# A change to a kernel

A Trainium2 kernel in Tile for eight cores. Each change is traced through the code before it is run; then its result is given, and at the end why.

## The inputs

From the reference program:

~~~python
D_MODEL = 1024
BATCH = 1
SEQ = 256
DEPTH = 4
GRID_W = 64
CTX_LEN = 256
N_MIXERS = 3
N_MLA_LAYERS = (DEPTH + 2) // 3
N_NA_LAYERS = (DEPTH + 1) // 3
N_SWA_LAYERS = DEPTH // 3
D_FF = -(-8 * D_MODEL // (3 * 256)) * 256
NORM_EPS = 1e-6
ROPE_THETA = 10000.0
NEG_INF = -1e30
Q_BLOCK = 128
MLA_HEADS = D_MODEL // 128
MLA_Q_LORA = D_MODEL // 4
MLA_KV_LORA = D_MODEL // 4
MLA_NOPE = 128
MLA_ROPE = 64
MLA_V = 128
NA_HEADS = D_MODEL // 64
NA_HEAD_DIM = 64
NA_WIN_ROWS = 8
NA_WIN_COLS = 16
SWA_HEADS = D_MODEL // 64
SWA_KV_HEADS = SWA_HEADS // 8
SWA_HEAD_DIM = 64
SWA_WINDOW = 128
SWA_BLOCK = 128
kernel_name = "hybrid_mla_na_swa_dit_trunk"
_drawn_inputs = setup_float32
def setup_float32(seed: int = 0) -> dict:
    key = jax.random.key(0)
    keys = iter(jax.random.split(key, 32))
    D = D_MODEL
    def normal(shape, std=1.0):
        return jax.random.normal(next(keys), shape, jnp.float32) * std
    def weight(shape, fan_in, gain=1.0):
        return normal(shape, gain * fan_in ** -0.5)
    def norm_gain(shape):
        return 1.0 + normal(shape, 0.05)
    return {
        "x": normal((BATCH, SEQ, D)),
        "c": normal((BATCH, D)),
        "ctx": normal((BATCH, CTX_LEN, D)),
        "c_ctx": normal((D,)),
        "w_mod": weight((DEPTH, D, 6 * D), D, 0.5),
        "b_mod": normal((DEPTH, 6 * D), 0.02),
        "g_pre_mix": norm_gain((DEPTH, D)),
        "g_post_mix": norm_gain((DEPTH, D)),
        "g_pre_ffn": norm_gain((DEPTH, D)),
        "g_post_ffn": norm_gain((DEPTH, D)),
        "w_ffn_in": weight((DEPTH, D, 2 * D_FF), D),
        "w_ffn_out": weight((DEPTH, D_FF, D), D_FF),
        "mla_w_in": weight((N_MLA_LAYERS, D, MLA_Q_LORA + MLA_KV_LORA + MLA_ROPE), D),
        "mla_g_q": norm_gain((N_MLA_LAYERS, MLA_Q_LORA)),
        "mla_w_uq": weight((N_MLA_LAYERS, MLA_Q_LORA, MLA_HEADS * (MLA_NOPE + MLA_ROPE)), MLA_Q_LORA),
        "mla_g_kv": norm_gain((N_MLA_LAYERS, MLA_KV_LORA)),
        "mla_w_ukv": weight((N_MLA_LAYERS, MLA_KV_LORA, MLA_HEADS * (MLA_NOPE + MLA_V)), MLA_KV_LORA),
        "mla_w_o": weight((N_MLA_LAYERS, MLA_HEADS * MLA_V, D), MLA_HEADS * MLA_V),
        "na_w_qkv": weight((N_NA_LAYERS, D, 3 * NA_HEADS * NA_HEAD_DIM), D),
        "na_rpb": normal((N_NA_LAYERS, NA_HEADS, 2 * NA_WIN_ROWS - 1, 2 * NA_WIN_COLS - 1), 0.1),
        "na_w_o": weight((N_NA_LAYERS, NA_HEADS * NA_HEAD_DIM, D), NA_HEADS * NA_HEAD_DIM),
        "swa_w_qkv": weight((N_SWA_LAYERS, D, (SWA_HEADS + 2 * SWA_KV_HEADS) * SWA_HEAD_DIM), D),
        "swa_sink": normal((N_SWA_LAYERS, SWA_HEADS), 0.5),
        "swa_w_o": weight((N_SWA_LAYERS, SWA_HEADS * SWA_HEAD_DIM, D), SWA_HEADS * SWA_HEAD_DIM),
    }
def setup_float32(seed=0):
    import zlib
    import numpy as np
    out = dict(_drawn_inputs(seed))
    spreads = {}
    factors = {'mla_g_q': 6.902, 'na_rpb': 8.0, 'swa_sink': 24.796}
    for name, (base, spread) in spreads.items():
        noise = np.random.default_rng([zlib.crc32(name.encode()), seed]).standard_normal(out[name].shape)
        drawn = base * np.exp(spread * noise) if base else spread * noise
        out[name] = jnp.asarray(drawn.astype(out[name].dtype))
    for name, factor in factors.items():
        out[name] = (out[name] * factor).astype(out[name].dtype)
    return out
def setup_inputs():
    return {k: jnp.asarray(v).astype(jnp.bfloat16) for k, v in setup_float32(0).items()}
~~~

## The kernel

This version passes the check below.

~~~python
import numpy as np
import ml_dtypes
import concourse.bass as bass
import concourse.tile as tile
from concourse import mybir
BF = mybir.dt.bfloat16
F32 = mybir.dt.float32
AF = mybir.ActivationFunctionType
OP = mybir.AluOpType
AX = mybir.AxisListType
GROUP = [list(range(8))]
ALL = ("core_a", "core_b", "hbm")
EPS = 1e-6
NEG = -1e30
T = 32
FF = 352
def input_shard_spec():
    return {
        "x": (None, ALL, None),
        "ctx": (None, ALL, None),
        "w_ffn_out": (None, ALL, None),
        "mla_w_uq": (None, None, ALL),
        "mla_w_ukv": (None, None, ALL),
        "na_rpb": (None, ALL, None, None),
        "swa_sink": (None, ALL),
    }
def _tables():
    t = np.arange(256)
    inv = 10000.0 ** (-np.arange(16, dtype=np.float64) / 16)
    ang = np.concatenate([(t // 64)[:, None] * inv, (t % 64)[:, None] * inv], axis=-1)
    cos, sin = np.cos(ang).T, np.sin(ang).T
    c2 = np.concatenate([cos, cos], 0)
    s2 = np.concatenate([-sin, sin], 0)
    p = np.arange(128)
    ident = np.eye(128)
    ones = np.ones((128, 128))
    pdup = ((p[:, None] % 64) == (p[None, :] % 64)).astype(np.float64)
    flip = ((p[:, None] // 64 == p[None, :] // 64) & (p[:, None] % 64 == 63 - p[None, :] % 64)).astype(np.float64)
    q = p[:, None]
    k = p[None, :]
    m0 = np.where(k <= q, 0.0, NEG)
    m1 = np.where(k >= q, 0.0, NEG)
    qc = 63 - (p % 64)
    cs = np.clip(qc - 8, 0, 48)
    kc = np.arange(64)
    nam = np.where((kc[None, :] >= cs[:, None]) & (kc[None, :] < cs[:, None] + 16), 0.0, NEG)
    first = np.concatenate([ident, ones, pdup], 1)
    rest = np.concatenate(
        [flip, np.concatenate([c2, s2], 0), np.concatenate([c2, c2], 0), np.concatenate([s2, s2], 0), m0, m1, nam], 1
    )
    ctxcs = np.zeros((128, 256))
    ctxcs[0:64] = 1.0
    cspe = np.concatenate([np.concatenate([c2, s2], 0), ctxcs], 1)
    bf = lambda a: np.ascontiguousarray(a.astype(ml_dtypes.bfloat16))
    return bf(first), bf(rest), bf(cspe)
def kernel(tc, ins, outs):
    nc = tc.nc
    first_np, rest_np, cspe_np = _tables()
    first_d = nc.inline_tensor(first_np, name="tab_first")
    rest_d = nc.inline_tensor(rest_np, name="tab_rest")
    cspe_d = nc.inline_tensor(cspe_np, name="tab_cspe")
    pid = nc.sync.partition_id()
    kv = pid // 4
    nc.scalar.preload_act_table_set("natural_log_exp_and_others")
    from contextlib import ExitStack
    with ExitStack() as es:
        cst = es.enter_context(tc.sbuf_pool(name="cst", bufs=1))
        wmp = es.enter_context(tc.sbuf_pool(name="wmp", bufs=3))
        wfp = es.enter_context(tc.sbuf_pool(name="wfp", bufs=2))
        wop = es.enter_context(tc.sbuf_pool(name="wop", bufs=2))
        wap = es.enter_context(tc.sbuf_pool(name="wap", bufs=1))
        act = es.enter_context(tc.sbuf_pool(name="act", bufs=2))
        big = es.enter_context(tc.psum_pool(name="big", bufs=6))
        stp = es.enter_context(tc.psum_pool(name="stp", bufs=1))
        paced = []
        def dma(out, in_, depth=2):
            d = nc.sync.dma_start(out=out, in_=in_)
            if len(paced) >= depth:
                tc.add_manual_dep(
                    d.ins,
                    paced[-depth].ins.name,
                    mybir.DependencyInfo(mybir.DependencyClass.Sync, mybir.DependencyReason.DATA),
                    reason="pace",
                )
            paced.append(d)
        qdma = nc.scalar.dma_start
        def c_tile(shape, dt, name):
            return cst.tile(shape, dt, name=name, tag=name)
        def a_tile(shape, dt, tag, bufs=None):
            if bufs is None:
                return act.tile(shape, dt, name=tag, tag=tag)
            return act.tile(shape, dt, name=tag, tag=tag, bufs=bufs)
        def bank(dt=F32):
            return big.tile([128, 512] if dt == F32 else [128, 1024], dt, name="bank", tag="bank")
        sm0 = c_tile([16, 128], BF, "sm0")
        sm1 = c_tile([34, 128], BF, "sm1")
        sm2 = c_tile([126, 128], BF, "sm2")
        rows = lambda nm: ins[nm][:, :].rearrange("l (k p) -> (l k) p", p=128)
        qdma(out=sm0[0:8, :], in_=rows("c"))
        qdma(out=sm0[8:16, :], in_=ins["c_ctx"][:].rearrange("(k p) -> k p", p=128))
        tf = c_tile([128, 384], BF, "tf")
        qdma(out=tf[:], in_=first_d[:, :])
        dma(out=sm1[0:2, :], in_=ins["b_mod"][0, 0:2048].rearrange("(m n) -> m n", m=2)[:, bass.ds(pid * 128, 128)], depth=8)
        xin = {"c": c_tile([32, 1024], BF, "xin_c"), "x": c_tile([32, 1024], BF, "xin_x")}
        qdma(out=xin["c"][:], in_=ins["ctx"][0, :, :])
        qdma(out=sm1[2:34, :], in_=rows("g_pre_mix"))
        qdma(out=xin["x"][:], in_=ins["x"][0, :, :])
        ident, ones, pdup = tf[:, 0:128], tf[:, 128:256], tf[:, 256:384]
        wm0 = wmp.tile([128, 8, 2, 128], BF, name="wmod", tag="wmod")
        src0 = ins["w_mod"][0, :, :].rearrange("(k p) n -> p k n", p=128)
        for m in range(2):
            dma(out=wm0[:, :, m, :], in_=src0[:, :, bass.ds(pid * 128 + m * 1024, 128)], depth=8)
        def load_bias():
            for a, nm in enumerate(["mla_g_q", "mla_g_kv"]):
                dma(out=sm2[22 + a * 4 : 26 + a * 4, :], in_=rows(nm), depth=8)
            for a, nm in enumerate(["g_post_mix", "g_pre_ffn", "g_post_ffn"]):
                dma(out=sm2[30 + a * 32 : 62 + a * 32, :], in_=rows(nm), depth=8)
            dma(out=sm2[0:4, :], in_=ins["b_mod"][0, 2048:6144].rearrange("(r m p) -> r m p", m=4, p=128)[bass.ds(pid, 1), :, :].rearrange("r m p -> (r m) p"), depth=8)
            for l in range(1, 4):
                dma(out=sm2[l * 6 - 2 : l * 6 + 4, :], in_=ins["b_mod"][l, :].rearrange("(r m p) -> r m p", m=6, p=128)[bass.ds(pid, 1), :, :].rearrange("r m p -> (r m) p"), depth=8)
        wmod = {}
        def load_wmod(i):
            src = ins["w_mod"][i, :, :].rearrange("(k p) n -> p k n", p=128)
            wmod[i] = []
            base, wid = (2048, 256) if i == 0 else (0, 384)
            for h in range(2):
                w = wmp.tile([128, 8, wid], BF, name="wmod", tag="wmod")
                for kk in range(2):
                    dma(
                        out=w[:, kk * 4 : kk * 4 + 4, :],
                        in_=src[:, kk * 4 : kk * 4 + 4, bass.ds(pid * (2 * wid) + base + h * wid, wid)],
                        depth=4 if i == 0 else 2,
                    )
                wmod[i].append(w)
        tr = c_tile([128, 1216], BF, "tr")
        cs_own = c_tile([128, 2, T], BF, "cs_own")
        mla = []
        def load_wo(src, dp=2):
            w = wop.tile([128, 8, 1024], BF, name="wo", tag="wo")
            src = src.rearrange("(k p) n -> p k n", p=128)
            for kk in range(4):
                dma(out=w[:, kk * 2 : kk * 2 + 2, :], in_=src[:, kk * 2 : kk * 2 + 2, :], depth=dp)
            return w
        def load_mla(j):
            d = {}
            dp = 4 if j == 0 else 2
            d["win"] = wap.tile([128, 8, 576], BF, name="mwin", tag="mwin")
            wsrc = ins["mla_w_in"][j, :, :].rearrange("(k p) n -> p k n", p=128)
            for kk in range(4):
                dma(out=d["win"][:, kk * 2 : kk * 2 + 2, :], in_=wsrc[:, kk * 2 : kk * 2 + 2, :], depth=3 if j == 0 else dp)
            if j == 0:
                load_bias()
                dma(out=cs_own[:], in_=cspe_d[:, :].rearrange("p (s n) -> p s n", s=2)[:, :, bass.ds(pid * T, T)], depth=8)
            d["uq"] = wap.tile([128, 2, 256], BF, name="muq", tag="muq")
            dma(out=d["uq"][:, :, 0:192], in_=ins["mla_w_uq"][j, :, :].rearrange("(k p) n -> p k n", p=128), depth=dp)
            d["ukv"] = wap.tile([128, 2, 256], BF, name="mukv", tag="mukv")
            dma(out=d["ukv"][:], in_=ins["mla_w_ukv"][j, :, :].rearrange("(k p) n -> p k n", p=128), depth=dp)
            if j == 0:
                dma(out=tr[:], in_=rest_d[:, :], depth=dp)
                d["wo"] = load_wo(ins["mla_w_o"][j, :, :], dp)
            d["wpe"] = wap.tile([128, 8, 128], BF, name="mwpe", tag="mwpe")
            mla.append(d)
        def derive_mla(j):
            d = mla[j]
            cp = nc.vector.tensor_copy if j else nc.scalar.copy
            cp(d["wpe"][:, :, 0:64], d["win"][:, :, 512:576])
            cp(d["wpe"][:, :, 64:96], d["win"][:, :, 544:576])
            cp(d["wpe"][:, :, 96:128], d["win"][:, :, 512:544])
        def derive_uq(j):
            d = mla[j]
            nc.vector.tensor_copy(d["uq"][:, :, 192:224], d["uq"][:, :, 160:192])
            nc.vector.tensor_copy(d["uq"][:, :, 224:256], d["uq"][:, :, 128:160])
        ffn = []
        def load_ffn(i):
            dp = 3 if i == 0 else 2
            w = wfp.tile([128, 8, 2, FF], BF, name="fin", tag="fin")
            src = ins["w_ffn_in"][i, :, :].rearrange("(k p) (g n) -> p k g n", p=128, g=2)
            for g in range(2):
                for kk in range(2):
                    dma(out=w[:, kk * 4 : kk * 4 + 4, g, :], in_=src[:, kk * 4 : kk * 4 + 4, g, bass.ds(pid * FF, FF)], depth=dp)
            wo = wfp.tile([128, 3, 1024], BF, name="fout", tag="fout")
            for kk in range(2):
                dma(out=wo[:, kk, :], in_=ins["w_ffn_out"][i, kk * 128 : kk * 128 + 128, :], depth=dp)
            dma(out=wo[0:96, 2, :], in_=ins["w_ffn_out"][i, 256:352, :], depth=dp)
            ffn.append((w, wo))
        load_mla(0)
        load_wmod(0)
        flip = tr[:, 0:128]
        csx = tr[:, 128:384]
        c2t = tr[:, 384:640]
        s2t = tr[:, 640:896]
        m0, m1 = tr[:, 896:1024], tr[:, 1024:1152]
        nam = tr[:, 1152:1216]
        csc = c_tile([128, 1], F32, "csc")
        nc.vector.memset(csc[0:64, :], 1.0)
        nc.vector.memset(csc[64:128, :], 0.0)
        epsb = c_tile([128, 1], F32, "epsb")
        nc.vector.memset(epsb[:], EPS)
        load_ffn(0)
        load_wmod(1)
        naw = c_tile([128, 8, 3, 128], BF, "naw")
        nsrc = ins["na_w_qkv"][0, :, :].rearrange("(k p) (j n) -> p k j n", p=128, j=3)
        for j in range(3):
            for kk in range(2):
                dma(out=naw[:, kk * 4 : kk * 4 + 4, j, :], in_=nsrc[:, kk * 4 : kk * 4 + 4, j, bass.ds(pid * 128, 128)])
        nawo = load_wo(ins["na_w_o"][0, :, :])
        braw = c_tile([128, 2, 2, 256], BF, "braw")
        rpb = ins["na_rpb"]
        for h in range(2):
            for qr in range(4):
                src = bass.AP(rpb[:].tensor, h * 465 + (7 - qr) * 31 - 48, [[1, 64], [31, 4], [1, 64]])
                a = qr % 2
                dma(out=braw[a * 64 : a * 64 + 64, h, qr // 2, :].rearrange("p (r c) -> p r c", r=4), in_=src)
        load_ffn(1)
        load_wmod(2)
        sww = c_tile([128, 8, 4, 128], BF, "sww")
        swv = c_tile([128, 8, 64], BF, "swv")
        ssrc = ins["swa_w_qkv"][0, :, :].rearrange("(k p) n -> p k n", p=128)
        dma(out=sww[:, :, 0, :], in_=ssrc[:, :, bass.ds(pid * 128, 128)])
        dma(out=sww[:, :, 2, 0:64], in_=ssrc[:, :, bass.ds(kv * 64 + 1024, 64)])
        dma(out=swv[:], in_=ssrc[:, :, bass.ds(kv * 64 + 1152, 64)])
        swo = load_wo(ins["swa_w_o"][0, :, :])
        sinkr = c_tile([128, 2], BF, "sinkr")
        dma(out=sinkr[:], in_=ins["swa_sink"][:, :].partition_broadcast(128) if False else bass.AP(ins["swa_sink"][:].tensor, 0, [[0, 128], [1, 2]]))
        load_ffn(2)
        load_wmod(3)
        load_mla(1)
        mla[1]["wo"] = load_wo(ins["mla_w_o"][1, :, :])
        load_ffn(3)
        bias = c_tile([128, 2, 2, 256], BF, "bias")
        sinkp = c_tile([128, 2], F32, "sinkp")
        nsink = c_tile([128, 2], F32, "nsink")
        def derive_na():
            for h in range(2):
                for qt in range(2):
                    v = lambda t: t[:, h, qt, :].rearrange("p (r c) -> p r c", r=4)
                    nc.vector.scalar_tensor_tensor(
                        out=v(bias), in0=v(braw), scalar=8.0, in1=nam.unsqueeze(1).broadcast_to([128, 4, 64]), op0=OP.mult, op1=OP.add
                    )
        def derive_swa():
            qv = sww[:, :, 0, :].rearrange("p k (h s d) -> p k h s d", h=2, s=2)
            qs = sww[:, :, 1, :].rearrange("p k (h s d) -> p k h s d", h=2, s=2)
            for s in range(2):
                for h in range(2):
                    nc.vector.tensor_copy(qs[:, :, h, s, :], qv[:, :, h, 1 - s, :])
            nc.vector.tensor_copy(sww[:, :, 2, 64:128], sww[:, :, 2, 0:64])
            for h in range(2):
                for s in range(2):
                    nc.vector.tensor_copy(
                        sww[:, :, 3, h * 64 + s * 32 : h * 64 + s * 32 + 32], sww[:, :, 2, (1 - s) * 32 : (1 - s) * 32 + 32]
                    )
            nc.vector.tensor_copy(sinkp[:], sinkr[:])
            nc.vector.tensor_scalar(out=nsink[:], in0=sinkr[:], scalar1=-1.0, scalar2=None, op0=OP.mult)
        ps = bank(BF)
        nc.tensor.transpose(ps[:, 0:16], sm0[:, :], ident[0:16, 0:16])
        smT0 = c_tile([128, 16], F32, "smT0")
        nc.vector.tensor_copy(smT0[:], ps[:, 0:16])
        esc = c_tile([128, 16], F32, "esc")
        nc.scalar.activation(esc[:], smT0[:], AF.Exp, scale=-1.0)
        nc.vector.tensor_scalar(out=esc[:], in0=esc[:], scalar1=1e18, scalar2=1.0, op0=OP.min, op1=OP.add)
        nc.vector.reciprocal(esc[:], esc[:])
        sc = c_tile([128, 8, 2], BF, "sc")
        nc.vector.tensor_tensor(
            out=sc[:].rearrange("p k s -> p s k"),
            in0=esc[:].rearrange("p (s k) -> p s k", s=2),
            in1=smT0[:].rearrange("p (s k) -> p s k", s=2),
            op=OP.mult,
        )
        res = {}
        for n in "cx":
            res[n] = c_tile([128, 8, T], F32, f"res_{n}")
        def tokens_in(n):
            psx = bank(BF)
            for k in range(8):
                nc.tensor.transpose(psx[:, k * 32 : k * 32 + 32], xin[n][:, k * 128 : k * 128 + 128], ident[0:32, 0:32])
            nc.vector.tensor_copy(res[n][:].rearrange("p k t -> p (k t)"), psx[:, 0:256])
        smT1 = c_tile([128, 34], F32, "smT1")
        ps = bank(BF)
        nc.tensor.transpose(ps[:, 0:34], sm1[:, :], ident[0:34, 0:34])
        nc.vector.tensor_copy(smT1[:], ps[:, 0:34])
        smT2 = c_tile([128, 126], F32, "smT2")
        def small2():
            ps = bank(BF)
            nc.tensor.transpose(ps[:, 0:126], sm2[:, :], ident[0:126, 0:126])
            nc.vector.tensor_copy(smT2[:], ps[:, 0:126])
        def gain(a, i):
            c0 = 2 if a == 0 else 30 + (a - 1) * 32
            return (smT1 if a == 0 else smT2)[:, c0 + i * 8 : c0 + i * 8 + 8]
        vec = [None] * 4
        stb = stp.tile([128, 512], F32, name="st", tag="st")
        stx = {"x": stb[:, 0:256], "c": stb[:, 256:512]}
        idle = stp.tile([128, 512], F32, name="idle", tag="idle")
        def warm(us):
            for _ in range(int(us / 0.107)):
                nc.tensor.matmul(idle[:, 0:256], ident, tf[:, 0:256], start=True, stop=True)
        def mod_part(i, part, ws, bsrc, cols, nm):
            ps = bank()[:, 0 : nm * 2]
            for m in range(nm):
                for k in range(8):
                    nc.tensor.matmul(ps[:, m * 2 : m * 2 + 2], ws(k, m), sc[:, k, :], start=k == 0, stop=k == 7)
            mt = a_tile([128, 6, 2], F32, "modtx")
            nc.vector.tensor_tensor(
                out=mt[:, 0:nm, :],
                in0=ps.rearrange("p (m s) -> p m s", s=2),
                in1=bsrc[:, cols : cols + nm].unsqueeze(2).broadcast_to([128, nm, 2]),
                op=OP.add,
            )
            M = c_tile([128, 8, nm * 2], F32, f"mods{i}{part}")
            with tc.collective(replica_groups=GROUP, shared_outs=[M[:]], sems=1, stream="m") as cc:
                (recv,) = cc.sems
                inc = cc.remote_dma_broadcast_einops(
                    M[:], mt[:, 0:nm, :].rearrange("p m s -> p (m s)"), remote_sem=recv, repeat="R p f -> S p R f"
                )
                cc.wait_inc(recv, inc, acquire=[M[:]])
            return M
        bc = lambda ap: ap.unsqueeze(2).broadcast_to([128, 8, T])
        def mod_vecs(i, mv, which):
            g = lambda a: gain(a, i).unsqueeze(2).broadcast_to([128, 8, 2])
            V = c_tile([128, len(which), 8, 2], F32, f"vec{i}{which}")
            d = vec[i] if vec[i] is not None else {"x": {}, "c": {}}
            for q, w in enumerate(which):
                m, ga, nm = {"A": (1, 0, "Am"), "G": (2, 1, "Gm"), "F": (4, 2, "Af"), "H": (5, 3, "Gf")}[w]
                if w in "AF":
                    nc.vector.scalar_tensor_tensor(out=V[:, q], in0=mv(m), scalar=1.0, in1=g(ga), op0=OP.add, op1=OP.mult)
                else:
                    nc.vector.tensor_tensor(out=V[:, q], in0=mv(m), in1=g(ga), op=OP.mult)
                for s, n in enumerate("xc"):
                    d[n][nm] = bc(V[:, q, :, s])
            for w, m, nm in (("A", 0, "Bm"), ("F", 3, "Bf")):
                if w in which:
                    B = c_tile([128, 8, 2], BF, f"sh{i}{w}")
                    nc.vector.tensor_copy(B[:], mv(m))
                    for s, n in enumerate("xc"):
                        d[n][nm] = bc(B[:, :, s])
            vec[i] = d
        def mods0a():
            M = mod_part(0, "a", lambda k, m: wm0[:, k, m, :], smT1, 0, 2)
            mod_vecs(0, lambda m: M[:].rearrange("p r (m s) -> p m r s", s=2)[:, m], "A")
        def mods0b():
            M = mod_part(0, "b", lambda k, m: wmod[0][m // 2][:, k, m % 2 * 128 : m % 2 * 128 + 128], smT2, 0, 4)
            v = M[:].rearrange("p r (m s) -> p (r m) s", s=2).rearrange("p (j k) s -> p j k s", j=4)
            mod_vecs(0, lambda m: v[:, m - 2], "GFH")
        def mods(i):
            M = mod_part(i, "", lambda k, m: wmod[i][m // 3][:, k, m % 3 * 128 : m % 3 * 128 + 128], smT2, i * 6 - 2, 6)
            v = M[:].rearrange("p r (m s) -> p (r m) s", s=2).rearrange("p (j k) s -> p j k s", j=6)
            mod_vecs(i, lambda m: v[:, m], "AGFH")
        def rstd_of(n, sq, tag):
            q = stq[n] = 1 - stq.get(n, 0)
            st = stx[n][:, q * 32 : 32 + q * 32]
            for b in range(8):
                nc.tensor.matmul(st, ones, sq[:, b, :], start=b == 0, stop=b == 7)
            lr = a_tile([128, T], F32, f"l{tag}")
            r = a_tile([128, T], BF, tag)
            nc.scalar.activation(lr[:], st, AF.Ln, scale=1.0 / 1024.0, bias=epsb[:, 0:1])
            nc.scalar.activation(r[:], lr[:], AF.Exp, scale=-0.5)
            return r
        stq = {}
        def prenorm(n, A, B, first=False):
            sq = a_tile([128, 8, T], BF, f"sq_{n}")
            nc.scalar.activation(sq[:], res[n][:], AF.Square)
            y = a_tile([128, 8, T], BF, f"y_{n}", 1)
            rb = lambda r: r[:].unsqueeze(1).broadcast_to([128, 8, T])
            if first:
                r = rstd_of(n, sq, f"r_{n}")
                nc.vector.tensor_tensor(out=y[:], in0=res[n][:], in1=rb(r), op=OP.mult)
                yield 0.3, 3.0
                yield "need", "mods0a"
                nc.vector.tensor_tensor(out=y[:], in0=y[:], in1=A(), op=OP.mult)
            else:
                nc.vector.tensor_tensor(out=y[:], in0=res[n][:], in1=A(), op=OP.mult)
                r = rstd_of(n, sq, f"r_{n}")
                nc.vector.tensor_tensor(out=y[:], in0=y[:], in1=rb(r), op=OP.mult)
            h = a_tile([128, 8, T], BF, f"h_{n}", 1)
            mark[1] = nc.vector.tensor_tensor(out=h[:], in0=y[:], in1=B(), op=OP.add)
            return h
        def gather(n, src, f):
            ev = a_tile([128, 8, f], BF, f"ev_{n}", 1)
            with tc.collective(replica_groups=GROUP, shared_outs=[ev[:]], sems=1, stream=n) as cc:
                (recv,) = cc.sems
                inc = cc.remote_dma_broadcast_einops(ev[:], src, remote_sem=recv, repeat="R p f -> S p R f")
                cc.wait_inc(recv, inc, acquire=[ev[:]])
            return ev
        def exchange(n, tx):
            rx = a_tile([128, 8, 256], BF, f"rx_{n}", 1)
            with tc.collective(replica_groups=GROUP, shared_outs=[rx[:]], sems=1, stream=n) as cc:
                (recv,) = cc.sems
                inc = cc.remote_dma_broadcast_einops(rx[:], tx[:], remote_sem=recv, rearrange="R p S f -> S p R f")
                cc.wait_inc(recv, inc, acquire=[rx[:]])
            return rx
        def heads_out(n, oT, wo):
            rx = a_tile([128, 8, T], BF, f"ra_{n}", 1)
            with tc.collective(replica_groups=GROUP, shared_outs=[rx[:]], sems=1, stream=n) as cc:
                (recv,) = cc.sems
                inc = cc.remote_dma_broadcast_einops(
                    rx[:], oT[:].rearrange("p (s t) -> p s t", s=8), remote_sem=recv, rearrange="R p S f -> S p R f"
                )
                cc.wait_inc(recv, inc, acquire=[rx[:]])
            def mm(o, u):
                for f in range(4):
                    fb = u * 4 + f
                    for r in range(8):
                        nc.tensor.matmul(
                            o[:, f * T : f * T + T], wo[:, r, fb * 128 : fb * 128 + 128], rx[:, r, :], start=r == 0, stop=r == 7
                        )
            yield 0.1, 2.0
            return mm
        def outproj(n, kt):
            tx = a_tile([128, 8, 256], BF, f"tx_{n}", 1)
            txv = tx[:].rearrange("p s (f t) -> p f s t", f=8)
            L = len(kt)
            groups = [(0, 1), (2, 3), (4, 5), (6,), (7,)]
            banks = [None] * 5
            def mm(g, ks, f):
                if banks[g] is None:
                    banks[g] = bank()
                fb = groups[g][f]
                for i in ks:
                    w, a = kt[i]
                    nc.tensor.matmul(
                        banks[g][:, f * 256 : f * 256 + 256], w[:, fb * 128 : fb * 128 + 128], a, start=i == 0, stop=i == L - 1
                    )
            if L > 1:
                for g in range(2):
                    mm(g, range(L - 1), 0)
            for g, fbs in enumerate(groups):
                for f in range(len(fbs)):
                    mm(g, range(L - 1, L) if L > 1 and g < 2 and f == 0 else range(L), f)
                w = len(fbs)
                src = banks[g][:, 0 : w * 256].rearrange("p (f s t) -> p f s t", f=w, s=8)
                dst = txv[:, fbs[0] : fbs[0] + w]
                if g % 2 == 0:
                    nc.scalar.copy(dst, src)
                else:
                    nc.vector.tensor_copy(dst, src)
                if g == 1:
                    yield 0.107 * 4 * L, 0.0
            rx = exchange(n, tx)
            yield 0.1 * 4 * L, 2.9
            def mm(o, u):
                for r in range(8):
                    nc.tensor.matmul(o[:, 0:128], ident, rx[:, r, u * 128 : u * 128 + 128], start=r == 0, stop=r == 7)
            return mm
        def residual(n, mm, G):
            sq = a_tile([128, 8, T], BF, f"sq_{n}")
            t1 = a_tile([128, 8, T], BF, f"t1_{n}", 1)
            o = [bank(), bank()]
            for u in range(2):
                mm(o[u], u)
            for u in range(2):
                fs = slice(u * 4, u * 4 + 4)
                ov = o[u][:, 0:128].rearrange("p (f t) -> p f t", f=4)
                if u == 0:
                    nc.scalar.activation(sq[:, fs], ov, AF.Square)
                nc.vector.tensor_tensor(out=t1[:, fs], in0=ov, in1=G[:, fs], op=OP.mult)
                if u == 1:
                    nc.scalar.activation(sq[:, fs], ov, AF.Square)
            yield 0.85, 0.7
            r = rstd_of(n, sq, f"r_{n}")
            nc.vector.tensor_tensor(out=t1[:], in0=t1[:], in1=r[:].unsqueeze(1).broadcast_to([128, 8, T]), op=OP.mult)
            mark[0] = nc.vector.tensor_tensor(out=res[n][:], in0=res[n][:], in1=t1[:], op=OP.add)
            yield 0.25, 1.8
        def ffn_block(n, i, ev):
            w, wo = ffn[i]
            hv = ev[:].rearrange("p r (f t) -> p f r t", f=8)
            kt = []
            gs = [None] * 3
            pu = None
            for g, m in ((0, 0), (0, 1), (0, 2), (1, 0), (1, 1), (1, 2)):
                sz = 128 if m < 2 else 96
                ps = bank()[0:sz, 0:256]
                for k in range(8):
                    nc.tensor.matmul(ps, w[:, k, g, m * 128 : m * 128 + sz], hv[:, k], start=k == 0, stop=k == 7)
                if g == 0:
                    e = a_tile([128, 256], F32, f"e_{n}")
                    nc.scalar.activation(e[0:sz, :], ps, AF.Exp, scale=-1.0)
                    nc.vector.tensor_scalar(out=e[0:sz, :], in0=e[0:sz, :], scalar1=1e18, scalar2=1.0, op0=OP.min, op1=OP.add)
                    nc.scalar.activation(e[0:sz, :], e[0:sz, :], AF.Ln)
                    nc.scalar.activation(e[0:sz, :], e[0:sz, :], AF.Exp, scale=-1.0)
                    gt = a_tile([128, 256], BF, f"gs{m}_{n}", 1)
                    nc.vector.tensor_tensor(out=gt[0:sz, :], in0=ps, in1=e[0:sz, :], op=OP.mult)
                    gs[m] = gt
                else:
                    h = a_tile([128, 256], BF, f"hf{m}_{n}", 1)
                    nc.vector.tensor_tensor(out=h[0:sz, :], in0=ps, in1=gs[m][0:sz, :], op=OP.mult)
                    kt.append((wo[0:sz, m, :], h[0:sz, :]))
                yield 0.86, 0.0
            return (yield from outproj(n, kt))
        def softmax(n, S, nk, scale, sink=None):
            u = smi[0] = (smi[0] + 1) % 4
            nm = a_tile([128, 1], F32, f"nm{u}_{n}")
            nc.vector.reduce_max(nm[:], S[:, 0 : nk * 128], axis=AX.X)
            if sink is None:
                nc.vector.tensor_scalar(out=nm[:], in0=nm[:], scalar1=-scale, scalar2=None, op0=OP.mult)
            else:
                nc.vector.tensor_scalar(out=nm[:], in0=nm[:], scalar1=-scale, scalar2=nsink[:, sink : sink + 1], op0=OP.mult, op1=OP.min)
            P = a_tile([128, nk * 128], BF, f"P_{n}", 4)
            sm = a_tile([128, 1], F32, f"sm{u}_{n}")
            nc.scalar.activation(P[:, 0 : nk * 128], S[:, 0 : nk * 128], AF.Exp, scale=scale, bias=nm[:], accum_out=sm[:])
            if sink is not None:
                ek = a_tile([128, 1], F32, f"ek{u}_{n}")
                nc.scalar.activation(ek[:], nm[:], AF.Exp, bias=sinkp[:, sink : sink + 1])
                nc.vector.tensor_tensor(out=sm[:], in0=sm[:], in1=ek[:], op=OP.add)
            nc.vector.reciprocal(sm[:], sm[:])
            nc.vector.tensor_scalar(out=P[:, 0 : nk * 128], in0=P[:, 0 : nk * 128], scalar1=sm[:], scalar2=None, op0=OP.mult)
            return P
        smi = [0]
        def transP(P, nk, PT, qt, e):
            pt = bank(BF)
            for k in range(nk):
                nc.tensor.transpose(pt[:, k * 128 : k * 128 + 128], P[:, k * 128 : k * 128 + 128], ident)
            o, i_ = PT[:, 0:nk, qt * 128 : qt * 128 + 128], pt[:, 0 : nk * 128].rearrange("p (k q) -> p k q", k=nk)
            if e:
                nc.scalar.copy(o, i_)
            else:
                nc.vector.tensor_copy(o, i_)
        mk = {}
        def mla_lat(n, j, h):
            d = mla[j]
            si = "xc".index(n)
            pv = bank()[:, 0 : 5 * T].rearrange("p (m t) -> p m t", m=5)
            for m in range(5):
                for k in range(8):
                    w = d["win"][:, k, m * 128 : m * 128 + 128] if m < 4 else d["wpe"][:, k, :]
                    nc.tensor.matmul(pv[:, m, :], w, h[:, k, :], start=k == 0, stop=k == 7)
            if n == "c" and j == 0:
                small2()
            sq = a_tile([128, 4, T], BF, f"sl_{n}")
            nc.scalar.activation(sq[:], pv[:, 0:4, :], AF.Square)
            pe = a_tile([128, T], BF, f"pe_{n}")
            nc.vector.tensor_tensor(out=pe[:], in0=pv[:, 4, :], in1=cs_own[:, si, :], op=OP.mult)
            t2 = a_tile([128, 4, T], BF, f"t2_{n}")
            for a in range(2):
                gq = smT2[:, 22 + a * 4 + j * 2 : 24 + a * 4 + j * 2].unsqueeze(2).broadcast_to([128, 2, T])
                nc.vector.tensor_tensor(out=t2[:, a * 2 : a * 2 + 2, :], in0=pv[:, a * 2 : a * 2 + 2, :], in1=gq, op=OP.mult)
            yield 1.1, 0.4
            st = stx[n][:, 64:128].rearrange("p (a t) -> p a t", a=2)
            for a in range(2):
                for b in range(2):
                    nc.tensor.matmul(st[:, a, :], ones, sq[:, a * 2 + b, :], start=b == 0, stop=b == 1)
            r = a_tile([128, 2, T], F32, f"rl_{n}")
            nc.scalar.activation(r[:], st, AF.Ln, scale=1.0 / 256.0, bias=epsb[:, 0:1])
            nc.scalar.activation(r[:], r[:], AF.Exp, scale=-0.5)
            tl = a_tile([128, 5, T], BF, f"tl_{n}")
            pd = stx[n][:, 128:160]
            nc.tensor.matmul(pd, pdup, pe[:], start=True, stop=True)
            nc.vector.tensor_copy(tl[:, 4, :], pd)
            for a in range(2):
                tm = nc.vector.tensor_tensor(
                    out=tl[:, a * 2 : a * 2 + 2, :],
                    in0=t2[:, a * 2 : a * 2 + 2, :],
                    in1=r[:, a, :].unsqueeze(1).broadcast_to([128, 2, T]),
                    op=OP.mult,
                )
            ev = gather(n, tl[:].rearrange("p m t -> p (m t)"), 5 * T)
            if n == "c" and j == 0:
                with tc.issue_after(tm.ins):
                    derive_uq(0)
            yield 0.2, 3.0
            return ev
        def mla_kv(n, j, ev):
            d = mla[j]
            L = ev[:].rearrange("p r (m t) -> p m r t", m=5)
            kn = a_tile([128, 256], BF, f"kn_{n}", 1)
            kp = a_tile([128, 256], BF, f"kp_{n}", 1)
            vv = a_tile([128, 2, 128], BF, f"vv_{n}", 1)
            kvl = a_tile([128, 2, 256], BF, f"kvl_{n}", 1)
            nc.vector.tensor_copy(kvl[:].rearrange("p k (r t) -> p k r t", r=8), L[:, 2:4])
            nc.gpsimd.tensor_copy(kp[:].rearrange("p (r t) -> p r t", r=8), L[:, 4])
            ps = bank()
            for k in range(2):
                nc.tensor.matmul(ps[:, 0:256], d["ukv"][:, k, 0:128], L[:, 2 + k], start=k == 0, stop=k == 1)
            for tt in range(2):
                for k in range(2):
                    nc.tensor.matmul(
                        ps[:, 256 + tt * 128 : 384 + tt * 128],
                        kvl[:, k, tt * 128 : tt * 128 + 128],
                        d["ukv"][:, k, 128:256],
                        start=k == 0,
                        stop=k == 1,
                    )
            nc.scalar.copy(kn[:], ps[:, 0:256])
            nc.scalar.copy(vv[:].rearrange("p t v -> p (t v)"), ps[:, 256:512])
            mk[n] = (kn, kp, vv)
            yield 0.4, 0.0
        def mla_attn(n, j, ev):
            d = mla[j]
            L = ev[:].rearrange("p r (m t) -> p m r t", m=5)
            ps = bank()
            for k in range(2):
                nc.tensor.matmul(ps[:, 0:256], d["uq"][:, k, 0:128], L[:, k], start=k == 0, stop=k == 1)
            ps2 = bank()
            for k in range(2):
                nc.tensor.matmul(ps2[:, 0:256], d["uq"][:, k, 128:256], L[:, k], start=k == 0, stop=k == 1)
            qn = a_tile([128, 256], BF, f"qn_{n}", 1)
            qp = a_tile([128, 256], BF, f"qp_{n}", 1)
            nc.scalar.copy(qn[:], ps[:, 0:256])
            if n == "x":
                nc.vector.tensor_tensor(out=qp[:], in0=ps2[:, 0:256], in1=csx, op=OP.mult)
            else:
                nc.vector.tensor_scalar(out=qp[:], in0=ps2[:, 0:256], scalar1=csc[:, 0:1], scalar2=None, op0=OP.mult)
            yield 0.4, 0.0
            if not (n == "c" and False):
                yield from mla_kv(n, j, ev)
                events[("kv", n, j * 3)] = 0
            yield 0.0, 0.5
            srcs = ["c", "x"] if n == "x" else ["c"]
            if n == "x":
                yield "need", ("kv", "c", j * 3)
            nk = 2 * len(srcs)
            PT = a_tile([128, nk, 256], BF, f"PT0_{n}", 1)
            Ps = []
            for qt in range(2):
                S = bank()
                for i, s in enumerate(srcs):
                    kn, kp, _ = mk[s]
                    nc.tensor.matmul(S[:, i * 256 : i * 256 + 256], qn[:, qt * 128 : qt * 128 + 128], kn[:], start=True, stop=False)
                    nc.tensor.matmul(S[:, i * 256 : i * 256 + 256], qp[:, qt * 128 : qt * 128 + 128], kp[:], start=False, stop=True)
                Ps.append(softmax(n, S, nk, 192.0 ** -0.5))
            yield 0.2 * nk, 1.4
            for qt in range(2):
                transP(Ps[qt], nk, PT, qt, qt % 2)
                yield 0.06 * nk, 0.3
            po = bank()
            for k in range(nk):
                vv = mk[srcs[k // 2]][2]
                nc.tensor.matmul(po[:, 0:256], vv[:, k % 2, :], PT[:, k, :], start=k == 0, stop=k == nk - 1)
            oT = a_tile([128, 256], BF, f"oT_{n}", 1)
            nc.scalar.copy(oT[:], po[:, 0:256])
            yield 0.1 * nk, 0.0
            return (yield from heads_out(n, oT, d["wo"]))
        def heads2(n, qT, kvs, vd, wo, extra=None, sinks=False):
            nk = 2 * len(kvs)
            oT = a_tile([128, 256], BF, f"oT_{n}", 1)
            Ps = {}
            for h in range(2):
                hp = slice(h * 64, h * 64 + 64)
                for qt in range(2):
                    S = bank()
                    for i, (kT, _) in enumerate(kvs):
                        segs = extra(i, h, qt) if extra is not None else [(0, 256, None)]
                        for lo, hi, ad in segs:
                            reg = S[:, i * 256 + lo : i * 256 + hi]
                            nc.tensor.matmul(reg, qT[hp, qt * 128 : qt * 128 + 128], kT[hp, lo:hi], start=True, stop=ad is None)
                            if ad is not None:
                                nc.tensor.matmul(reg, ad[0], ad[1], start=False, stop=True)
                    Ps[h, qt] = softmax(n, S, nk, 0.125, sink=h if sinks else None)
                yield 0.12 * nk, 0.0 if h == 0 else 0.8
            po = bank()
            for h in range(2):
                hp = slice(h * 64, h * 64 + 64)
                PT = a_tile([128, nk, 256], BF, f"PT{h}_{n}", 1)
                for qt in range(2):
                    transP(Ps[h, qt], nk, PT, qt, qt % 2)
                    yield 0.06 * nk, 0.4
                for k in range(nk):
                    V = kvs[k // 2][1]
                    lhs = V[:, k % 2, h * 64 : h * 64 + 64] if vd == 128 else V[:, k % 2, :]
                    nc.tensor.matmul(po[hp, 0:256], lhs, PT[:, k, :], start=k == 0, stop=k == nk - 1)
            nc.scalar.copy(oT[:], po[:, 0:256])
            yield 0.1 * nk, 0.0
            return (yield from heads_out(n, oT, wo))
        nak = {}
        def proj(hv, w):
            ps = bank()
            for k in range(8):
                nc.tensor.matmul(ps[:, 0:256], w(k), hv[:, k], start=k == 0, stop=k == 7)
            return ps
        def flat(n, ev):
            hc = a_tile([128, 8, 256], BF, "hc", 1)
            src = ev[:].rearrange("p r (f t) -> p f r t", f=8)
            for q in range(2):
                nc.vector.tensor_copy(hc[:, q * 4 : q * 4 + 4, :].rearrange("p f (r t) -> p f r t", r=8), src[:, q * 4 : q * 4 + 4])
            return hc
        def vproj(n, hc, w, vd):
            ps = bank()
            V = a_tile([128, 2, vd], BF, f"V_{n}", 1)
            for tt in range(2):
                for k in range(8):
                    nc.tensor.matmul(
                        ps[:, tt * vd : tt * vd + vd], hc[:, k, tt * 128 : tt * 128 + 128], w(k), start=k == 0, stop=k == 7
                    )
            nc.scalar.copy(V[:].rearrange("p t v -> p (t v)"), ps[:, 0 : 2 * vd])
            return V
        def na_block(n, ev):
            hv = ev[:].rearrange("p r (f t) -> p f r t", f=8)
            hc = flat(n, ev)
            qk = [None, None]
            for j in (1, 0):
                ps = proj(hv, lambda k: naw[:, k, j, :])
                t = a_tile([128, 256], BF, f"qk{j}_{n}", 1)
                if j:
                    nc.vector.tensor_copy(t[:], ps[:, 0:256])
                else:
                    nc.scalar.copy(t[:], ps[:, 0:256])
                qk[j] = t
                yield 0.86, 0.0
            V = vproj(n, hc, lambda k: naw[:, k, 2, :], 128)
            nak[n] = (qk[1], V)
            events[("kv", n, 1)] = 0
            yield 1.0, 0.0
            if n == "x":
                yield "need", ("kv", "c", 1)
                kvs = [nak["c"], nak["x"]]
                extra = lambda i, h, qt: [(0, 256, (flip, bias[:, h, qt, :]) if i == 1 else None)]
            else:
                kvs, extra = [nak["c"]], None
            return (yield from heads2(n, qk[0], kvs, 128, nawo, extra))
        swk = {}
        def swa_block(n, ev):
            hv = ev[:].rearrange("p r (f t) -> p f r t", f=8)
            hc = flat(n, ev)
            qk = [None, None]
            for j in (1, 0):
                t = a_tile([128, 256], BF, f"qk{j}_{n}", 1)
                ps = proj(hv, lambda k: sww[:, k, j * 2, :])
                if n == "c":
                    if j:
                        nc.vector.tensor_copy(t[:], ps[:, 0:256])
                    else:
                        nc.scalar.copy(t[:], ps[:, 0:256])
                else:
                    for k in range(8):
                        nc.tensor.matmul(ps[:, 256:512], sww[:, k, j * 2 + 1, :], hv[:, k], start=k == 0, stop=k == 7)
                    ta = a_tile([128, 256], F32, "ropa", 1)
                    tb = a_tile([128, 256], F32, "ropb", 1)
                    nc.vector.tensor_tensor(out=ta[:], in0=ps[:, 0:256], in1=c2t, op=OP.mult)
                    nc.vector.tensor_tensor(out=tb[:], in0=ps[:, 256:512], in1=s2t, op=OP.mult)
                    nc.vector.tensor_tensor(out=t[:], in0=ta[:], in1=tb[:], op=OP.add)
                qk[j] = t
                yield 0.86 if n == "c" else 1.7, 0.0
            V = vproj(n, hc, lambda k: swv[:, k, :], 64)
            swk[n] = (qk[1], V)
            events[("kv", n, 2)] = 0
            yield 0.6, 0.0
            if n == "x":
                yield "need", ("kv", "c", 2)
                kvs = [swk["c"], swk["x"]]
                def extra(i, h, qt):
                    if i == 0:
                        return [(0, 256, None)]
                    if qt == 0:
                        return [(0, 128, None), (128, 256, (ident, m0))]
                    return [(0, 128, (ident, m1)), (128, 256, None)]
            else:
                kvs, extra = [swk["c"]], None
            return (yield from heads2(n, qk[0], kvs, 64, swo, extra, sinks=True))
        events = {}
        def mix_in(n, i):
            yield "need", ("mods", i)
            h = yield from prenorm(n, lambda: vec[i][n]["Am"], lambda: vec[i][n]["Bm"], first=i == 0)
            if i in (0, 3):
                yield 0.25, 1.5
                return (yield from mla_lat(n, i // 3, h))
            ev = gather(n, h[:].rearrange("p f t -> p (f t)"), 256)
            if n == "c" and i == 2:
                with tc.issue_after(mark[1].ins):
                    derive_swa()
            yield 0.25, 3.9
            return ev
        def mix(n, i, ev):
            if i in (0, 3):
                return mla_attn(n, i // 3, ev)
            return na_block(n, ev) if i == 1 else swa_block(n, ev)
        def layer(n, i, ev):
            rx = yield from mix(n, i, ev)
            yield "need", ("gates", i)
            yield from residual(n, rx, vec[i][n]["Gm"])
            h = yield from prenorm(n, lambda: vec[i][n]["Af"], lambda: vec[i][n]["Bf"])
            ev = gather(n, h[:].rearrange("p f t -> p (f t)"), 256)
            yield 0.25, 3.9
            if n == "c":
                events[("ffn", i)] = 0
            rx = yield from ffn_block(n, i, ev)
            yield from residual(n, rx, vec[i][n]["Gf"])
            with tc.issue_after(mark[0].ins):
                if n == "x" and i == 0:
                    derive_na()
                elif n == "c" and i == 1:
                    derive_mla(1)
                    derive_uq(1)
        def stream(n):
            if n == "x":
                yield 0.0, 3.0
            tokens_in(n)
            yield 0.2, 0.5
            for i in range(4):
                ev = yield from mix_in(n, i)
                if n == "c" and i == 3:
                    yield from mla_kv(n, 1, ev)
                    events[("kv", n, 3)] = 0
                    return
                yield from layer(n, i, ev)
        mark = [None, None]
        def side():
            yield 0.0, 0.1
            mods0a()
            events["mods0a"] = events[("mods", 0)] = 0
            derive_mla(0)
            yield 0.5, 13.0
            mods0b()
            events[("gates", 0)] = 0
            yield 0.8, 1.0
            for i in range(1, 4):
                yield "need", ("ffn", i - 1)
                yield 0.0, 3.0
                mods(i)
                events[("mods", i)] = events[("gates", i)] = 0
                yield 1.3, 0.0
        def merge(gens, order):
            clock = 0.0
            ready = {n: 0.0 for n in gens}
            block = {n: None for n in gens}
            while gens:
                for n in gens:
                    if block[n] is not None and block[n] in events:
                        ready[n] = max(ready[n], events[block[n]])
                        block[n] = None
                live = [n for n in order if n in gens and block[n] is None]
                now = [n for n in live if ready[n] <= clock]
                n = now[0] if now else min(live, key=lambda q: ready[q])
                if ready[n] - clock > 0.4 and clock > 5.0:
                    warm((ready[n] - clock) * 0.7)
                clock = max(clock, ready[n])
                try:
                    a, b = next(gens[n])
                except StopIteration:
                    del gens[n]
                    continue
                if a == "need":
                    block[n] = b
                    continue
                clock += a * 1.22
                ready[n] = clock + b
                for k in events:
                    if events[k] == 0:
                        events[k] = clock
        with tc.manual_schedule(engines={mybir.EngineType.PE}):
            merge({"m": side(), "c": stream("c"), "x": stream("x")}, "mcx")
        rb = a_tile([128, 8, T], BF, "rb")
        nc.vector.tensor_copy(rb[:], res["x"][:])
        pz = bank(BF)
        for fb in range(8):
            q, b = fb // 2, fb % 2
            nc.tensor.transpose(pz[q * 32 : q * 32 + 32, b * 128 : b * 128 + 128], rb[:, fb, :], ident, tile_position=(0, q * 32))
        ot = a_tile([128, 256], BF, "ot")
        nc.vector.tensor_copy(ot[:], pz[:, 0:256])
        ev = gather("x", ot[:], 256)
        for q in range(4):
            dst = outs[0][0, :, :].rearrange("(r t) n -> t r n", t=T)
            (nc.sync if q % 2 else nc.scalar).dma_start(out=dst[:, :, q * 256 : q * 256 + 256], in_=ev[q * 32 : q * 32 + 32, :, :])
~~~

## The check

Each version is built for the chip and then run in the instruction-level simulator with its race detector on. The run must end, and the outputs must be finite and agree with the reference within bounds. A version can fail by a data race, a semaphore race, a deadlock, NaN or inf, wrong values, a read of memory that it has not written, or a refusal by the build. The simulator fills memory that was never written with NaN and refuses most reads of bytes that still belong to an earlier tile. Tile gives a tile its slot at its first write; tiles of one tag take their slots in the order in which the code first writes them, while other ready work may be reordered; a deadlock over slots is found when the kernel is built.

## Change 1, to the kernel above

~~~diff
--- before.py
+++ after.py
@@ -835,7 +835,7 @@
                     if events[k] == 0:
                         events[k] = clock
         with tc.manual_schedule(engines={mybir.EngineType.PE}):
-            merge({"m": side(), "c": stream("c"), "x": stream("x")}, "mcx")
+            merge({"m": side(), "c": stream("c"), "x": stream("x")}, "mxc")
         rb = a_tile([128, 8, T], BF, "rb")
         nc.vector.tensor_copy(rb[:], res["x"][:])
         pz = bank(BF)
~~~

### Trace

1. The diff has one hunk: the last argument of `merge` goes from `"mcx"` to `"mxc"`. No tile, tag, shape, semaphore or index is edited. What changes is which generator `now[0]` picks when `c` and `x` are both ready, and so the program order of everything that the two streams emit.

2. Which writes does one stream make for the other with no `need` between them? `small2()` (writes `smT2`) and `derive_uq(0)` run in `c`'s `mla_lat`. `derive_swa()` runs in `c`'s `mix_in` for i == 2, and `derive_mla(1)` runs at the end of `c`'s layer 1. `derive_na()` runs at the end of `x`'s layer 0, and only `x` reads `bias`. The explicit guards are `("mods", i)`, `("gates", i)`, `("kv", "c", ...)`, `"mods0a"` and, in `side()`, `("ffn", i - 1)`.

3. First trips by hand, clock += 1.22·a. `m` gets ready 0.1 and `x` 3.0; `c` runs `tokens_in` (0.244, ready 0.744); `m` runs `mods0a` (0.854, ready 13.854). `c` prenorm ends at 1.22, ready 4.22. `x` runs `tokens_in` at 3.0 and prenorm at 3.744, ready 7.11. `c` reaches `mla_lat` at 6.025 and emits `small2()`; clock 7.367. `x` resumes prenorm, ready 9.172. `c` emits `derive_uq(0)` at 7.767. `x` enters `mla_lat` only at 9.172. So `smT2` and `uq` are written before `x` reads them; the initial `yield 0.0, 3.0` closes both.

4. First real tie: after `mods0b` the clock is 14.83, with `x` ready at 14.158 and `c` at 14.522. Now `x` goes first. Its attention still stops at `yield "need", ("kv", "c", j * 3)`, which `c` set at 12.134, so `mk["c"]` exists.

5. Layer 0 FFN: `c` starts at 28.63 and sets `("ffn", 0)`. `x` becomes ready at 31.435 and, since its six `yield 0.86, 0.0` leave it ready at once, takes nearly every following turn. `mods(1)` lands at 34.413. `x` finishes `outproj` at 42.689, while `c` has done only three of its six steps. `x` is now ahead.

6. Layer 1: `x` emits `derive_na()` at 50.545, then projects q, k, v by 58.068 and blocks on `("kv", "c", 1)`, set at about 67.7. Attention runs interleaved. `hc` has one slot, but `x`'s `vproj` precedes `c`'s `flat`, so nothing waits in a circle there. Both streams come to the layer 1 FFN with `x` ready near 83.5 and `c` near 84.2.

7. `x` runs all six FFN steps and `outproj`, to about 92.8. Only then does `c` set `("ffn", 1)`, near 93.8. `m` waits 3.0 and emits `mods(2)`, done near 98.6. `c` has by then done three of its FFN steps.

8. Does `("mods", 2)` hold `x` until `c` has emitted `derive_swa()`? That event depends on `c` entering its layer 1 FFN, not on finishing it. `x` ends its residual near 98.9, resumes near 100.7 and passes `yield "need", ("mods", 2)`. It emits its gather, ready near 105.2. `c` finishes `outproj` near 105.35, ready near 108.25, with two residual yields still to go before its `mix_in(c, 2)`.

9. So `x` enters `swa_block` near 105.4. It runs `ps = proj(hv, lambda k: sww[:, k, j * 2, :])` with j = 1, reading `sww[:, k, 2, 0:128]`, and then `sww[:, k, j * 2 + 1, :]`, plane 3. The loads wrote only `sww[:, :, 0, :]` and `sww[:, :, 2, 0:64]`. Columns 64:128 of plane 2 and all of planes 1 and 3 come solely from `derive_swa()`, which has not been emitted. No earlier write exists for a dependency to point to; the later copies can only be ordered after these reads. PE order is fixed by `manual_schedule`.

10. Does the later guard save it? `yield "need", ("kv", "c", 2)` stands after both projections and `vproj`. It protects `nsink` and `sinkp`, which `softmax` reads, but not `sww`. The margin of several clock units makes small arithmetic slips immaterial.

11. `derive_mla(1)`: `x`'s layer 2 attention waits on `("kv", "c", 2)`, which `c` sets after its layer 1, so those weights are derived in time.

12. Weighing: no circular wait or unordered pair was found earlier. The certain fault is the x stream's layer 2 projection reading `sww` bytes that nothing has written. NaN downstream would be its consequence; the read itself comes first. Forecast: the run is refused at a read of unwritten memory.

Verdict before the run: it reads memory that it has not written, or goes out of bounds (chance of passing: 4 in 100).

### Result

The version read memory that it had not written, or went out of bounds.

~~~text
concourse.bass_interp.WorkerFailure: Worker process crashed during simulation: 1 (exit code 1), 2 (exit code 1), 3 (exit code 1), 5 (exit code 1), 6 (exit code 1), 7 (exit code 1), 8 (exit code 1)
Worker 1 raised RuntimeError: Attempt to read data for sbuf tensor sww_227 (id: 35) accessed memory that's partially uninitialized
(The other workers' errors are in this exception's `raised`, and on stderr.)
~~~

## Trying a fix

Step 9 found this: Worker 1's partially uninitialized sww_227 (id 35) is sww, which x projects before c emits derive_swa(). The repair must emit derive_swa() once, before either stream's layer 2 projection; the first stream through mix_in can do that with "mxc" kept.

~~~diff
--- before.py
+++ after.py
@@ -753,5 +753,6 @@
                 return (yield from mla_lat(n, i // 3, h))
             ev = gather(n, h[:].rearrange("p f t -> p (f t)"), 256)
-            if n == "c" and i == 2:
+            if i == 2 and "swa" not in events:
+                events["swa"] = 0
                 with tc.issue_after(mark[1].ins):
                     derive_swa()
~~~

Whichever stream passes mix_in for layer 2 first now emits every copy into sww and the sink tiles, so both projections follow it in program order. No tile or slot is added. The copies move ahead of c's layer 1 tail on the Vector queue, but their loads wait only for layer 0 and mods(1). The remaining risk is a circular wait over hc or the PSUM banks; x's vproj should precede c's flat, which makes it small. Chance of passing: 84 in 100.

The patched version passed the check.

The pass confirms that emitting `derive_swa()` before both layer 2 projections removes the unwritten read, and that no circular wait over `hc` or the PSUM banks followed; the patched version was not run on a chip. The patch cures the fault and keeps `"mxc"`; the copies now enter the Vector queue from `x`. A `need` at the top of `swa_block`, on an event that `c` sets after `derive_swa()`, is another candidate.

## Why change 1 failed

The deciding rule is that Tile draws dependencies in the order of emission: a copy emitted after the matmul cannot be its producer, so Tile can only order it after the read. Under `"mcx"` only the favoured emission order protected these lines.

The fault would be real on a chip (not run): nothing there would stop the matmuls, which would multiply leftover SBUF bytes into wrong queries and keys.

The trace in hindsight. The forecast was right, for the right cause. Step 8 decided it, by showing that `("mods", 2)` depends on `c` merely entering its layer 1 FFN and so frees `x` too early; step 9 then named the unwritten planes. Recounting the `merge` clock gives 14.83 after `mods0b`, 42.69 and 92.80 for `x` ending `outproj`, 98.57 for `mods(2)`, and 105.36 for `x` entering `swa_block`, all agreeing. The result settles the point of step 10: the later guard does not save the read. Step 11's closing of `derive_mla(1)` holds in the code; the crash came too early to test it, and the patched version, which leaves those lines alone, passed.

To carry over. When a change reorders generators that emit instructions, check for each tile filled by one stream and read by another that the fill is emitted, or an explicit wait stands, before the first read, not merely before a later one.
